# A change to a kernel

A Trainium2 kernel in Tile. Each change is traced through the code before it is run; then its result is given, and at the end why.

## The inputs

From the reference program:

~~~python
D_MODEL = 1024
BATCH = 1
SEQ = 1024
DEPTH = 2
NORM_EPS = 1e-5
N_EVEN = (DEPTH + 1) // 2
N_ODD = DEPTH // 2
POOL_WINDOWS = (2, 4, 8, 16)
N_POOL_GROUPS = len(POOL_WINDOWS)
POOL_WIDTH = D_MODEL
POOL_GC = POOL_WIDTH // N_POOL_GROUPS
CONV_WIDTH = D_MODEL
CONV_K = 3
EVEN_WIDTH = POOL_WIDTH + CONV_WIDTH
EVEN_IN = POOL_WIDTH + 3 * CONV_WIDTH + EVEN_WIDTH
HEAD_DIM = 64
N_HEADS = D_MODEL // HEAD_DIM
N_KV_HEADS = 2
GROUP = N_HEADS // N_KV_HEADS
ATTN_WIDTH = N_HEADS * HEAD_DIM
KV_WIDTH = N_KV_HEADS * HEAD_DIM
ODD_IN = ATTN_WIDTH + 2 * KV_WIDTH + ATTN_WIDTH
WINDOW = 128
Q_BLOCK = 128
ROPE_THETA = 500000.0
ROT_DIMS = HEAD_DIM // 4
kernel_name = "hybrid_pool_shortconv_swa_sink_trunk"
_first_inputs = setup_inputs
~~~

The reference program's inputs, by name, type and shape:

~~~text
x: float32 [1, 1024, 1024]
positions: int32 [1, 1024]
norm_g: float32 [2, 1024]
w_in_even: float32 [1, 1024, 6144]
w_pool: float32 [1, 4, 256, 256]
pool_scale: float32 [1, 1024]
conv_w: float32 [1, 3, 1024]
w_out_even: float32 [1, 2048, 1024]
w_in_odd: float32 [1, 1024, 2304]
b_in_odd: float32 [1, 2304]
attn_sinks: float32 [1, 16]
w_out_odd: float32 [1, 1024, 1024]
b_out_odd: float32 [1, 1024]
final_norm_g: float32 [1024]
~~~

## The kernel

This version passes the check below. Parts that the changes do not touch are left out, as marked.

~~~python
import contextlib
from fractions import Fraction
import concourse.bass as bass
import concourse.tile as tile
from concourse import mybir
from concourse.masks import make_identity
from concourse._compat import with_exitstack
F32 = mybir.dt.float32
F32R = mybir.dt.float32r
BF16 = mybir.dt.bfloat16
I32 = mybir.dt.int32
AF = mybir.ActivationFunctionType
ALU = mybir.AluOpType
AX = mybir.AxisListType
PSUM = bass.MemoryType.PSUM
P = 128
D = 1024
S = 1024
KT = D // P
NB = S // P
HALF = 512
WINDOWS = (2, 4, 8, 16)
HD = 64
NH = 16
EPS = 1e-5
NEG = -3.0e38
INV_FREQ = (1.0, 0.1939227432012558, 0.03760603070259094, 0.007292664609849453,
            0.0014142135623842478, 0.00027424818836152554, 5.3182957344688475e-05,
            1.0313385246263351e-05)
WARM = 8
W_BUFS = 9
T3_BUFS = 14
LEAD = 3
AHEAD = 6
AHEAD1 = 9
WO_FIRST = [(0, 0), (1, 0), (0, 1), (1, 1)]
WO_PLAN = {(1, 0, 0): [(0, 2)], (1, 0, 2): [(1, 2)], (1, 0, 4): [(0, 3)], (1, 0, 6): [(1, 3)]}
STEPS = (1, 3, 4, 6)
PI_DIGITS = "3.14159265358979323846264338327950288419716939937510582097494459230781640628620899"
C_G1, C_G2, C_PS, C_W0, C_W1, C_W2, C_BZ, C_BO, C_BQ = (8 * i for i in range(9))
NCOL = 72
def _turn_pieces(n, bits):
    rest = 1 / (2 * Fraction(PI_DIGITS))
    step = Fraction(1, 2) ** (bits + 2)
    out = []
    for _ in range(n):
        q = round(rest / step)
        out.append(float(q * step))
        rest -= q * step
        step /= 2 ** bits
    return out
def _sin_cos_coeffs():
    pi = Fraction(PI_DIGITS)
    s, c, fact = [], [], Fraction(1)
    for n in range(0, 16):
        if n:
            fact *= n
        t = pi ** n / fact * (-1) ** (n // 2)
        (s if n % 2 else c).append(float(t))
    return s[:7], c[:8]
@with_exitstack
def trunk(ctx, tc, x, xT, g1, pos, cols, w_in, w_pool, w_out, w_l1, b_kv, sinks, w_o, g_fin, out):
    nc = tc.nc
    mm, tr = nc.tensor.matmul, nc.tensor.transpose
    act = nc.scalar.activation
    tt, stt, ts = nc.vector.tensor_tensor, nc.vector.scalar_tensor_tensor, nc.vector.tensor_scalar
    ptt = nc.gpsimd.tensor_tensor
    const = ctx.enter_context(tc.tile_pool(name="const", bufs=1))
    h1_dram = tc.dram_tile([2, D // 32, HALF, 32], F32, name="h1_dram")
    c_dram = tc.dram_tile([AHEAD, 2, P, HALF], F32, name="c_dram")
    o_dram = tc.dram_tile([16, 2, P, HALF], F32, name="o_dram")
    c1_dram = tc.dram_tile([AHEAD1, 2, P, HALF], F32, name="c1_dram")
    q_dram = tc.dram_tile([2, HD, NH, S], F32, name="q_dram")
    z_dram = tc.dram_tile([KT, P, S], F32, name="z_dram")
    pools = {}
    turn = [0]
    def psA(name=None):
        if "l1" in pools:
            return psB()
        turn[0] += 1
        return pools["ps"].tile([P, HALF], F32, name=name or ("psA", "psD")[turn[0] % 2], bufs=2)
    def psB(dtype=F32):
        return pools["ps"].tile([P, HALF], dtype, name="psB", bufs=4)
    colt = const.tile([P, NCOL], F32, name="colt")
    ident = const.tile([P, P], F32, name="ident")
    make_identity(nc, ident)
    identr = const.tile([P, P], F32R, name="identr")
    nc.vector.tensor_copy(out=identr, in_=ident)
    ones = const.tile([P, P], F32, name="ones")
    nc.gpsimd.memset(ones, 1.0)
    onesr = const.tile([P, P], F32R, name="onesr")
    nc.vector.tensor_copy(out=onesr, in_=ones)
    warm = const.tile([P, 1], F32, name="warm")
    act(out=warm, in_=ones[:, 0:1], func=AF.Silu)
    umask = const.tile([P, 1, P], I32, name="umask")
    nc.gpsimd.memset(umask, 1)
    nc.gpsimd.affine_select(out=umask[:, 0, :], in_=umask[:, 0, :], pattern=[[1, P]],
                            compare_op=ALU.is_gt, fill=0.0, base=0, channel_multiplier=-1)
    cinv = const.tile([P, 16], F32, name="cinv")
    for i in range(16):
        nc.gpsimd.memset(cinv[:, i:i + 1], 1.0 / (i + 1))
    rcol0 = const.tile([P, NB], F32, name="rcol0")
    rcol1 = const.tile([P, NB], F32, name="rcol1")
    def col(base, i):
        return colt[:, base + i:base + i + 1]
    def rsqrt_mean(pool, out_ap, sums, n, part=None):
        v = pool.tile([P, 8], F32, name="rs_v", bufs=2)[:, :n]
        y = pool.tile([P, 8], F32, name="rs_y", bufs=2)[:, :n]
        a = pool.tile([P, 8], F32, name="rs_a", bufs=2)[:, :n]
        if n == 1:
            h = pool.tile([P, 1], F32, name="rs_h", bufs=2)
            for dst, c in ((v, 1.0), (h, -0.5)):
                ts(out=dst, in0=sums, scalar1=part, scalar2=c / D, op0=ALU.add, op1=ALU.mult)
        else:
            ts(out=v, in0=sums, scalar1=1.0 / D, scalar2=EPS, op0=ALU.mult, op1=ALU.add)
        ts(out=y.bitcast(I32), in0=v.bitcast(I32), scalar1=-0.5, scalar2=float(0x5F3759DF),
           op0=ALU.mult, op1=ALU.add)
        for it in range(3):
            if n == 1:
                stt(out=a, in0=y, scalar=h, in1=y, op0=ALU.mult, op1=ALU.mult)
            else:
                tt(out=a, in0=y, in1=y, op=ALU.mult)
                stt(out=a, in0=a, scalar=-0.5, in1=v, op0=ALU.mult, op1=ALU.mult)
            stt(out=out_ap if it == 2 else y, in0=a, scalar=1.5, in1=y, op0=ALU.add, op1=ALU.mult)
    def diag_r(rcol, s):
        r = rcol[:, 4 * s:4 * s + 4]
        rh = const.tile([P, 4], F32R, name="rh", bufs=2)
        rl = const.tile([P, 4], F32, name="rl", bufs=2)
        nc.vector.tensor_copy(out=rh, in_=r)
        tt(out=rl, in0=r, in1=rh.bitcast(F32), op=ALU.subtract)
        dg = wp.tile([P, 2, 4, P], F32R, name="W")
        for i, v in enumerate((rh.bitcast(F32), rl)):
            tt(out=dg[:, i], in0=ident.unsqueeze(1).to_broadcast([P, 4, P]),
               in1=v.unsqueeze(2).to_broadcast([P, 4, P]), op=ALU.mult)
        return dg
    def spread_r(dg, bank):
        for i in range(2):
            mm(bank, lhsT=onesr, rhs=dg[:, i], start=(i == 0), stop=(i == 1))
        return bank
    def col_sums(acc):
        bank = psB()
        for b in range(4):
            mm(bank[:, 2 * b:2 * b + 2], lhsT=acc[:, b * P:(b + 1) * P], rhs=ones[:, 0:2],
               start=True, stop=True)
        return bank[:, 0:8].rearrange("p (b x) -> p b x", x=2)[:, :, 0]
    def split(dst_h, dst_l, src, sub=tt):
        nc.scalar.copy(out=dst_h, in_=src)
        sub(out=dst_l, in0=src, in1=dst_h.bitcast(F32), op=ALU.subtract)
    def mm3(dst, parts):
        n = len(parts)
        for i, (ah, al, bh, bl) in enumerate(parts):
            mm(dst, lhsT=ah, rhs=bh, start=(i == 0), stop=False)
            mm(dst, lhsT=ah, rhs=bl, start=False, stop=False)
            mm(dst, lhsT=al, rhs=bh, start=False, stop=(i == n - 1))
    def hs(s):
        return slice(s * HALF, (s + 1) * HALF)
    cos = const.tile([P, NB, 1, 8], F32, name="cos")
    sin = const.tile([P, NB, 1, 8], F32, name="sin")
    def rope_tables(pr):
        def rt(name, dtype=F32):
            return pr.tile([P, NB, 8], dtype, name=name)
        posi = pr.tile([P, NB], I32, name="posi")
        nc.sync.dma_start(out=posi, in_=pos)
        posf = pr.tile([P, NB, 1], F32, name="posf")
        nc.vector.tensor_copy(out=posf[:, :, 0], in_=posi)
        ang = rt("ang")
        for i, f in enumerate(INV_FREQ):
            ts(out=ang[:, :, i], in0=posf[:, :, 0], scalar1=f, scalar2=None, op0=ALU.mult)
        ah, al = rt("ah", F32R), rt("al")
        nc.vector.tensor_copy(out=ah, in_=ang)
        tt(out=al, in0=ang, in1=ah.bitcast(F32), op=ALU.subtract)
        MAGIC = 1.5 * 2.0 ** 23
        tq, tr_, tf = rt("tq"), rt("tr_"), rt("tf")
        def frac(dst, src):
            ts(out=tr_, in0=src, scalar1=MAGIC, scalar2=None, op0=ALU.add)
            ts(out=tr_, in0=tr_, scalar1=-MAGIC, scalar2=None, op0=ALU.add)
            tt(out=dst, in0=src, in1=tr_, op=ALU.subtract)
        first = True
        pieces = _turn_pieces(5, 12)
        for i, c in enumerate(pieces):
            for a in ((ah.bitcast(F32), al) if i < 4 else (ah.bitcast(F32),)):
                ts(out=tq, in0=a, scalar1=c, scalar2=None, op0=ALU.mult)
                for _ in range(2 if i < 2 else 1):
                    frac(tq, tq)
                if first:
                    nc.vector.tensor_copy(out=tf, in_=tq)
                    first = False
                else:
                    tt(out=tf, in0=tf, in1=tq, op=ALU.add)
        frac(tf, tf)
# ... lines 191 to 202 left out
    sink = const.tile([P, NH], F32, name="sink")
    nsink = const.tile([P, NH], F32, name="nsink")
    bkv = const.tile([P, 256], F32, name="bkv")
    def small_loads():
        nc.sync.dma_start(out=bkv, in_=b_kv.to_broadcast([P, 256]))
        nc.sync.dma_start(out=sink, in_=sinks.to_broadcast([P, NH]))
        ts(out=nsink, in0=sink, scalar1=-1.0, scalar2=None, op0=ALU.mult)
    wp = ctx.enter_context(tc.tile_pool(name="wp", bufs=W_BUFS, side="right"))
    p0 = tc.alloc_tile_pool(name="l0", bufs=4, side="right")
    def W(shape, dtype=F32):
        return wp.tile(shape, dtype, name="W")
    def T():
        return p0.tile([P, 16 + S], F32, name="T", bufs=4)
    def t3(dtype=F32):
        return pools["t3"].tile([P, HALF], dtype, name="t3", bufs=pools.get("t3n", T3_BUFS))
    KP = [P, KT, P]
    units = [w_out[m, kh] for s in range(2) for m in range(8) for kh in range(2)]
    raws, done = [], []
    def load_to(n):
        while len(raws) < min(n, len(units)):
            raws.append(W(KP))
            nc.sync.dma_start(out=raws[-1], in_=units[len(raws) - 1])
    def split_to(n):
        load_to(n)
        while len(done) < min(n, len(units)):
            h, lo = W(KP, F32R), W(KP, F32R)
            split(h, lo, raws[len(done)])
            done.append([(h[:, k, :], lo[:, k, :]) for k in range(KT)])
    taken = [0]
    def take(ahead=1):
        i = taken[0]
        taken[0] += 1
        split_to(i + 1 + ahead)
        load_to(i + 3 + ahead)
        return done[i]
    ordered = contextlib.ExitStack()
    def order():
        ordered.enter_context(tc.manual_schedule(
            engines={mybir.EngineType.Activation, mybir.EngineType.DVE, mybir.EngineType.SP}))
    order_ = ("A11", "S2", "S1", "S3", "A12", "A22", "S4")
    class Strassen:
        def __init__(self, src, pairs, first, c_dram, bank, s1, u2, keep0):
            self.src, self.pairs, self.first, self.c_dram = src, pairs, first, c_dram
            self.bank, self.s1, self.u2, self.keep0 = bank, s1, u2, keep0
            pr = [(i, n) for j in range(0, first, 2) for n in ("A11", "A12")
                  for i in range(j, min(j + 2, first))]
            pr += [(i, n) for i in range(first) for n in order_ if n not in ("A11", "A12")]
            pr += [(i, n) for i in range(first, len(pairs)) for n in order_]
            if keep0 is False:
                for i in range(first - 1):
                    pr.remove((i, "S4"))
                    pr.insert(pr.index((i + 1, "S2")) + 1, (i, "S4"))
            self.prods, self.at = pr, {p: i for i, p in enumerate(pr)}
            self.wraw, self.wsum, self.whl, self.ops = {}, {}, {}, {}
            self.prepared, self.lead, self.made = 0, 0, {}
            self.kept, self.c_bank, self.ahead = {}, {}, {}
            self.store, self.rest, self.defer = nc.sync.dma_start, None, False
        def load_w(self, i, j):
            self.wraw[i, j] = W(KP)
            nc.sync.dma_start(out=self.wraw[i, j], in_=self.src[self.pairs[i][j]])
        def load_for(self, n):
            if n < len(self.prods):
                i, what = self.prods[n]
                if what == "A11":
                    self.load_w(i, 0)
                if i < self.first and what == "S2":
                    self.load_w(i, 0)
                    self.load_w(i, 1)
        def prepare_to(self, n):
            while self.prepared < min(n, len(self.prods)):
# ... lines 273 to 277 left out
                a11, a12 = wraw[i, 0][:, 0:4], wraw[i, 0][:, 4:8]
                if not ahead:
                    if (i, 1) not in wraw:
                        self.load_w(i, 1)
                    a21, a22 = wraw[i, 1][:, 0:4], wraw[i, 1][:, 4:8]
# ... lines 283 to 287 left out
                if what == "S4":
                    tt(out=a12, in0=a12, in1=a11, op=ALU.subtract)
                src = a11 if what in ("A11", "S2") else a12 if what in ("A12", "S4") else \
                    a21 if what == "S3" else a22 if what == "A22" else self.wsum[i]
                hl = W([P, 2, 4, P], F32R)
                split(hl[:, 0], hl[:, 1], src)
# ... lines 294 to 299 left out
                elif i + 1 < len(self.pairs):
                    if what == "A12" or i < self.first and what == "S3":
                        self.load_w(i + 1, 0)
                    if what == "A22":
                        self.load_w(i + 1, 1)
        def product(self, dst, i, what, b, start=True):
            self.prepare_to(self.at[i, what] + 1 + self.lead)
            w, x = self.whl[i, what], self.ops[b]
            for k in range(4):
                for n, (hw, hx) in enumerate(((0, 0), (0, 1), (1, 0))):
                    mm(dst, lhsT=w[:, hw, k], rhs=x[hx][:, k], start=start and k + n == 0,
                       stop=k == 3 and n == 2, skip_group_check=not start)
        def go_ahead(self, *steps):
            for st in steps:
                i, what = self.prods[len(self.ahead)]
                j = int(what == "A12")
# ... lines 316 to 318 left out
                t = self.kept[i][:, j]
                nc.scalar.copy(out=t, in_=self.c_bank[i])
                if i or not self.keep0:
                    self.store(out=self.c_dram[i, j], in_=t)
                    t = self.c_dram[i, j]
                self.ahead[i, j] = t
                self.prepare_to(min(len(self.ahead) + LEAD, 2 * self.first + 3))
                for f in st:
                    f()
        def pair(self, i, outs, c11, steps=((),) * 5, after=lambda: None):
            bank, product = self.bank, self.product
            def run(n):
                for f in steps[n]:
                    f()
            if i < self.first:
                p1, c = self.ahead[i, 0], self.ahead[i, 1]
                if i or not self.keep0:
                    p1, c = t3(), t3()
                    for j, t in enumerate((p1, c)):
                        nc.sync.dma_start(out=t, in_=self.ahead[i, j])
                c11(c)
            else:
                p1 = t3()
                b1 = bank()
                product(b1, i, "A11", "B11")
                nc.scalar.copy(out=p1, in_=b1)
            o12, o21, o22 = outs
            u2_ = self.u2(i)
            b2 = bank()
            product(b2, i, "S2", "T2")
            tt(out=u2_, in0=b2, in1=p1, op=ALU.add)
            self.finish_pair()
            run(0)
            b3 = bank()
# ... lines 353 to 366 left out
            def rest():
                product(b3, i, "S4", "B22", False)
                tt(out=o12, in0=b3, in1=u2_, op=ALU.add)
                run(4)
                after()
            if self.defer:
                self.rest = rest
            else:
                rest()
        def finish_pair(self):
            if self.rest:
                self.rest, f = None, self.rest
                f()
    def cast(o, src, ks):
        return [lambda k=k: nc.scalar.copy(out=o[0][:, k], in_=src[:, k]) for k in ks]
    def low(o, src, ks):
        return [lambda k=k: tt(out=o[1][:, k], in0=src[:, k], in1=o[0][:, k].bitcast(F32),
                               op=ALU.subtract) for k in ks]
    def combine(out, a, b, op, ks):
        return [lambda k=k: tt(out=out[:, k], in0=a[:, k], in1=b[:, k], op=op) for k in ks]
    HK = (slice(0, 2), slice(2, 4))
    def run(steps):
        for f in steps:
            f()
    ps0 = tc.alloc_tile_pool(name="ps0", bufs=8, space=PSUM)
    bp = tc.alloc_tile_pool(name="bp", bufs=1)
    def bank():
        return ps0.tile([P, HALF], F32, name="b")
    U, Z, CH, BZ = ({} for _ in range(4))
    pairs = []
    def add(d, i, m0, m1):
        d[i] = len(pairs)
        pairs.append((m0, m1))
# ... lines 400 to 408 left out
    st0 = Strassen(w_in, pairs, AHEAD, c_dram, bank,
                   lambda i: pools["t3"].tile([P, 4, P], F32, name="S1", bufs=2) if i else
# ... lines 411 to 413 left out
    for n in ("T1", "B22", "B21", "T3", "T2", "B11"):
        ops[n] = tuple([bp.tile([P, 4, HALF], F32R, name=f"{n}{'hl'[i]}") for i in range(2)])
    yp = tc.alloc_tile_pool(name="yp", bufs=1)
    xp = tc.alloc_tile_pool(name="xp", bufs=1, side="right")
    Y = {n: yp.tile([P, 4, HALF], F32, name=f"y{n}") for n in ("11", "21", "12", "22")}
    wu = const.tile([P, 128], F32, name="wu")
    nc.vector.memset(wu, 0.0)
    wu = wu.bitcast(BF16)
    def warm_up(n):
        wb = bank()
        for _ in range(n):
            mm(wb[:, 0:256], lhsT=wu[:, 0:P], rhs=wu, start=True, stop=True)
    order()
    ss = const.tile([P, NB], F32, name="ss0")
    xb = {}
    gB = W([P, D])
    def load_x(b):
        xb[b] = T()[:, 0:D] if b < 4 else xp.tile([P, D], F32, name=f"x{b}")
        nc.sync.dma_start(out=xb[b], in_=x[b * P:(b + 1) * P, :])
    def square(b):
        act(out=W([P, D], BF16), in_=xb[b], func=AF.Square, accum_out=ss[:, b:b + 1])
    def normed(b):
        stt(out=xb[b], in0=xb[b], scalar=rcol0[:, b:b + 1], in1=gB, op0=ALU.mult, op1=ALU.mult)
    def turned(b):
        s, bb = divmod(b, 4)
        for kh in range(2):
            bk = bank()
            for i in range(4):
                k = 4 * kh + i
                tr(bk[:, i * P:(i + 1) * P], xb[b][:, k * P:(k + 1) * P], ident)
            (nc.vector.tensor_copy if kh and b < 4 else nc.scalar.copy)(
                out=Y[f"{kh + 1}{s + 1}"][:, :, bb * P:(bb + 1) * P],
                in_=bk.rearrange("p (k c) -> p k c", c=P))
# ... lines 447 to 480 left out
    tp = tc.alloc_tile_pool(name="tp", bufs=1, side="right", reuse_waits="tile")
    ops["T4"] = tuple([tp.tile([P, 4, HALF], F32R, name=f"T4{'hl'[i]}") for i in range(2)])
# ... lines 483 to 493 left out
    pools["t3"] = tc.alloc_tile_pool(name="bt", bufs=1, reuse_waits="tile")
    st0.lead = LEAD
    spilled, last = [], []
    def spill(f, s, t):
        spilled.append(nc.sync.dma_start(out=o_dram[f, s], in_=t))
# ... lines 499 to 517 left out
    def parts(src):
        res = []
        for s in range(2):
            h, lo = t3(F32R), t3(F32R)
            split(h, lo, half(src, s))
            res.append((h, lo))
        return res
    def half(t, s):
        return t[:, 16 + s * HALF:16 + (s + 1) * HALF]
    def silu_(dst, src):
        act(out=dst, in_=src, func=AF.Silu)
    def z_pair(i):
        o = [[t3(), t3()], [t3(), t3()]]
        pair(i, (o[0][1], o[1][0], o[1][1]), lambda b1: silu_(o[0][0], b1))
        for d in range(2):
            for s in range(2):
                if d or s:
                    silu_(o[d][s], o[d][s])
        return o
    def load_mix(g):
        raw = W([P, 2, 256])
        nc.sync.dma_start(out=raw, in_=w_pool[g])
        hl = W([P, 2, 2, 256], F32R)
        split(hl[:, 0], hl[:, 1], raw)
        return hl
    def mix(g, o, pl):
        w = load_mix(g)
        for s in range(2):
            for d in range(2):
                f = 2 * g + d
                dst = bank()
                mm3(dst, [(w[:, 0, c, d * P:(d + 1) * P], w[:, 1, c, d * P:(d + 1) * P],
                           pl[c][s][0], pl[c][s][1]) for c in range(2)])
                stt(out=o[d][s], in0=dst, scalar=col(C_PS, f), in1=o[d][s],
                    op0=ALU.mult, op1=ALU.mult)
                spill(f, s, o[d][s])
    def u_pair(g):
        ua = [T(), T()]
        for t in ua:
            nc.gpsimd.memset(t[:, 0:16], 0.0)
        pair(U[g], (half(ua[0], 1), half(ua[1], 0), half(ua[1], 1)),
             lambda c: nc.scalar.copy(out=half(ua[0], 0), in_=c))
        return [windows(t, WINDOWS[g]) for t in ua]
    def ch_pair(j):
        c0, c1, h0, h1_ = (t3() for _ in range(4))
        pair(CH[j], (c1, h0, h1_), lambda c: nc.scalar.copy(out=c0, in_=c))
        cu = T()
        nc.gpsimd.memset(cu[:, 0:16], 0.0)
        tt(out=half(cu, 0), in0=c0, in1=h0, op=ALU.mult)
        tt(out=half(cu, 1), in0=c1, in1=h1_, op=ALU.mult)
# ... lines 568 to 574 left out
    def bz_pair(j, v):
# ... lines 576 to 579 left out
        tt(out=b1_, in0=b1_, in1=v[:, hs(1)], op=ALU.mult)
        for s, (b, z) in enumerate(((b0, z0), (b1_, z1))):
            silu_(z, z)
            if f == 15:
                last.append(T()[:, 0:HALF])
                tt(out=last[s], in0=z, in1=b, op=ALU.mult)
                continue
            tt(out=z, in0=z, in1=b, op=ALU.mult)
            spill(f, s, z)
    def gated(g, src):
        pl = [parts(t) for t in src]
        mix(g, z_pair(Z[g]), pl)
    for g in range(4):
        src = u_pair(g)
        for j in (2 * g, 2 * g + 1):
            if j % 2 and g:
                gated(g, src)
            v = ch_pair(j)
            bz_pair(j, v)
        if g == 0:
            gated(g, src)
            with tc.tile_pool(name="rope", bufs=1) as pr, tc.issue_after(spilled[-1].ins):
# ... lines 602 to 608 left out
    big = ctx.enter_context(tc.tile_pool(name="big", bufs=16, reuse_waits="tile"))
    ps = tc.alloc_tile_pool(name="ps", bufs=4, space=PSUM, reuse_waits="tile")
    pools["ps"] = ps
    def U2(dtype=F32R):
        return big.tile([P, 2, HALF], dtype, name="U")
    late = []
    r0 = tc.alloc_tile_pool(name="r0", bufs=16, reuse_waits="tile")
    def operands(s, raw):
        res = []
        for f in range(0, 16, 2):
            h, lo = U2(), U2()
            for i in range(2):
                t = raw(f + i)
                split(h[:, i, :], lo[:, i, :], t)
                res.append((h[:, i, :], lo[:, i, :]))
            if s == 0 and f == 4:
                split_to(2)
        return res
    sp_order = contextlib.ExitStack()
    sp_order.enter_context(tc.manual_schedule(engines={mybir.EngineType.SP}))
    raw0 = {15: last[0]}
    for f in range(15):
        raw0[f] = r0.tile([P, HALF], F32, name="r")
        nc.sync.dma_start(out=raw0[f], in_=o_dram[f, 0])
        if f == 7:
            load_to(2)
# ... lines 635 to 638 left out
    yp = tc.alloc_tile_pool(name="y1", bufs=1, reuse_waits="tile")
    Y = {n: yp.tile([P, 4, HALF], F32, name=f"y{n}") for n in ("11", "21", "12", "22")}
    misc = tc.alloc_tile_pool(name="misc", bufs=1, side="right", reuse_waits="tile")
    bq_ = tc.alloc_tile_pool(name="b1", bufs=1, reuse_waits="tile")
    ops1 = {n: tuple([bq_.tile([P, 4, HALF], F32R, name=f"{n}{'hl'[i]}") for i in range(2)])
            for n in ("B11", "B21")}
    def t2():
        return misc.tile([P, HALF], F32, name="t2", bufs=4)
    def T2():
        return misc.tile([P, HALF], F32, name="T", bufs=4)
    def raw1(f):
        t = misc.tile([P, HALF], F32, name="raw", bufs=6)
        nc.sync.dma_start(out=t, in_=o_dram[f, 1])
        return t
    def put_aside(s, m, h1):
        hT = T2()
        nc.vector.transpose(out=hT, in_=h1.rearrange("p (r j) -> p j r", j=16))
        nc.sync.dma_start(
            out=h1_dram[s, 4 * m:4 * m + 4].rearrange("i (r j) c -> (i r) (j c)", j=16), in_=hT)
    rrow = [None, None]
    def stats1(s, acc):
        rsqrt_mean(const, rcol1[:, 4 * s:4 * s + 4], col_sums(acc), 4)
        rrow[s] = diag_r(rcol1, s)
    def spread1(s):
        dg, rrow[s] = rrow[s], misc.tile([P, HALF], F32, name="rrow", bufs=1)
        nc.scalar.copy(out=rrow[s], in_=spread_r(dg, psB()))
    def normed1(s, y):
        rb = rrow[s].unsqueeze(1).to_broadcast([P, 2, HALF])
        return [lambda k=k: tt(out=y[:, k], in0=y[:, k], in1=rb, op=ALU.mult) for k in HK]
    acc = None
    for s in range(2):
        for m in range(8):
            xin = T2()
            nc.sync.dma_start(out=xin, in_=xT[m * P:(m + 1) * P, hs(s)])
            if s == m == 0:
                sp_order.close()
# ... lines 675 to 682 left out
            if s == 1:
                y, o = (Y["11"], ops1["B11"]) if m < 4 else (Y["21"], ops1["B21"])
                if m == 0:
                    stats1(0, acc)
# ... lines 687 to 690 left out
                elif m in (3, 6):
                    run(cast(o, y, HK) + low(o, y, HK))
            if s == 0 and m == 7:
                oHL = operands(1, raw1)
            h1 = t2()
# ... lines 696 to 699 left out
            if m == 0:
                acc = misc.tile([P, HALF], F32, name="acc", bufs=2)
                act(out=acc, in_=h1, func=AF.Square)
            else:
                act(out=xin, in_=h1, func=AF.Square)
                tt(out=acc, in0=acc, in1=xin, op=ALU.add)
            put_aside(s, m, hb)
    st1 = Strassen(w_l1, [(8, 9)] + [(2 * i, 2 * i + 1) for i in (0, 1, 2, 3, 5, 6, 7, 8)],
                   AHEAD1, c1_dram, lambda: pools["ps"].tile([P, HALF], F32, name="b"),
                   lambda i: keep.tile([P, 4, P], F32, name="S1", bufs=1), lambda i: t3(), False)
    st1.ops.update(ops1)
    st1.load_for(0)
    st1.load_for(1)
    st1.prepare_to(2)
    ps.release()
    pools["ps"] = ps = tc.alloc_tile_pool(name="ps1", bufs=4, space=PSUM, reuse_waits="tile")
    pools["l1"] = True
    y11, y12, y21, y22 = Y["11"], Y["12"], Y["21"], Y["22"]
    class Tiles:
        def __init__(self):
            self.t = [U2(), U2()]
        def __getitem__(self, ix):
            k = ix[1]
            return self.t[k.start // 2] if isinstance(k, slice) else self.t[k // 2][:, k % 2]
    o1 = st1.ops
    st1.store = nc.scalar.dma_start
    st1.go_ahead([], [lambda: stats1(1, acc)], [lambda: spread1(1)],
                 [lambda: run(normed1(1, y22) + normed1(1, y12))])
    misc.release()
    keep = ctx.enter_context(tc.tile_pool(name="keep", bufs=1, side="right", reuse_waits="tile"))
    kT = keep.tile([P, 4, S], F32R, name="kT")
    vtok = keep.tile([P, NB, P], F32, name="vtok")
    neg = keep.tile([P, 1], F32, name="neg")
    nc.gpsimd.memset(neg, NEG)
    tp = tc.alloc_tile_pool(name="tp1", bufs=1, side="right", reuse_waits="tile")
    for n in ("T2", "T1", "T3", "T4"):
        o1[n] = (Tiles(), Tiles())
    o1["B22"] = tuple([tp.tile([P, 4, HALF], F32R, name=f"B22{'hl'[i]}") for i in range(2)])
    st1.go_ahead(combine(y12, y22, y12, ALU.subtract, HK),
                 cast(o1["T3"], y12, HK) + combine(y11, y12, y11, ALU.add, HK),
                 cast(o1["T2"], y11, HK) + low(o1["T3"], y12, HK),
# ... lines 741 to 747 left out
    pools["t3"] = ctx.enter_context(tc.tile_pool(name="t3b", bufs=1, reuse_waits="tile"))
    pools["t3n"] = 14
    st1.lead = LEAD
    p1_ = tc.alloc_tile_pool(name="l1", bufs=2, reuse_waits="tile")
    kvt = {}
    st1.defer = True
    st1.pair(0, [kvt.setdefault(n, t3()) for n in ((0, 1), (1, 0), (1, 1))],
             lambda c: kvt.setdefault((0, 0), c))
    def rotary(x, n, b):
        x1, x2 = x[:, :, 0:8], x[:, :, 8:16]
        c = cos[:, b, :, :].to_broadcast([P, n, 8])
        s_ = sin[:, b, :, :].to_broadcast([P, n, 8])
        t = [p1_.tile([P, n, 8], F32, name=f"rot{i}", bufs=2) for i in range(4)]
        ptt(out=t[0], in0=x1, in1=c, op=ALU.mult)
        ptt(out=t[1], in0=x2, in1=s_, op=ALU.mult)
        ptt(out=t[2], in0=x2, in1=c, op=ALU.mult)
        ptt(out=t[3], in0=x1, in1=s_, op=ALU.mult)
        ptt(out=x1, in0=t[0], in1=t[1], op=ALU.subtract)
        ptt(out=x2, in0=t[2], in1=t[3], op=ALU.add)
    khl = {}
    def kv(b):
# ... lines 769 to 772 left out
        kk = p1_.tile([P, 2, 1, HD], F32, name="kk")
# ... lines 774 to 776 left out
        kh = p1_.tile([P, 2, 2, HD], F32R, name="kh", bufs=3)
        kl = p1_.tile([P, 2, 2, HD], F32R, name="kl", bufs=3)
        kd = kk.to_broadcast([P, 2, 2, HD])
        nc.scalar.copy(out=kh, in_=kd)
        tt(out=kl, in0=kd, in1=kh.bitcast(F32), op=ALU.subtract)
        khl[b] = (kh, kl)
    def transpose_k(b):
        kh, kl = khl.pop(b)
        bank = psB(F32R)
        for g in range(2):
            tr(bank[:, 2 * g * P:(2 * g + 1) * P], kh[:, g], identr)
            tr(bank[:, (2 * g + 1) * P:(2 * g + 2) * P], kl[:, g], identr)
        nc.scalar.copy(out=kT[:, :, b * P:(b + 1) * P],
                       in_=bank.rearrange("p (a c) -> p a c", c=P).bitcast(F32))
    tabs = []
    for i, src in enumerate((cos, sin)):
        ex = p1_.tile([P, NB, 8, NH], F32, name="ex")
        nc.gpsimd.tensor_copy(out=ex, in_=src.rearrange("p b o i -> p (b o) i").unsqueeze(3)
                              .to_broadcast([P, NB, 8, NH]))
        tab = p1_.tile([P, S], F32, name=f"tab{i}", bufs=1)
        for s in range(2):
            bk = psB()
            for bb in range(4):
                tr(bk[:, bb * P:(bb + 1) * P], ex[:, 4 * s + bb].rearrange("p i h -> p (i h)"),
                   ident)
            nc.scalar.copy(out=tab[:, hs(s)], in_=bk)
        tabs.append(tab)
    kv_steps = [lambda: kv(0), lambda: kv(1)]
    for b in range(NB):
        if b + 2 < NB:
            kv_steps.append(lambda b=b: kv(b + 2))
        kv_steps.append(lambda b=b: transpose_k(b))
    def between(n=5):
        return [[kv_steps.pop(0)] if kv_steps else [] for _ in range(n)]
    def q_store(t, s, x, biased):
        hi, lo = t3(F32R), t3()
        if biased:
            nc.scalar.copy(out=hi, in_=x)
            tt(out=lo, in0=x, in1=hi.bitcast(F32), op=ALU.subtract)
        else:
            act(out=hi, in_=x, func=AF.Identity, bias=col(C_BQ, t))
            stt(out=lo, in0=x, scalar=col(C_BQ, t), in1=hi.bitcast(F32), op0=ALU.add,
                op1=ALU.subtract)
        for j, o in enumerate((hi.bitcast(F32), lo)):
            (nc.sync if j else nc.scalar).dma_start(out=q_dram[j, 8 * t:8 * t + 8, :, hs(s)].rearrange(
                "i h c -> (i h) c"), in_=o)
    def turn_pair(s, x1, x2):
        c, sn = tabs[0][:, hs(s)], tabs[1][:, hs(s)]
        a, b, d = t3(), t3(), t3()
        stt(out=a, in0=x1, scalar=col(C_BQ, 0), in1=c, op0=ALU.add, op1=ALU.mult)
        stt(out=b, in0=x2, scalar=col(C_BQ, 1), in1=sn, op0=ALU.add, op1=ALU.mult)
        stt(out=d, in0=x2, scalar=col(C_BQ, 1), in1=c, op0=ALU.add, op1=ALU.mult)
        stt(out=x1, in0=x1, scalar=col(C_BQ, 0), in1=sn, op0=ALU.add, op1=ALU.mult)
        tt(out=a, in0=a, in1=b, op=ALU.subtract)
        tt(out=d, in0=d, in1=x1, op=ALU.add)
        q_store(0, s, a, True)
        q_store(1, s, d, True)
    def q_pair(i):
        o = {n: t3() for n in ((0, 1), (1, 0), (1, 1))}
        def done(s):
            if i:
                for j in range(2):
                    q_store(2 * i + j, s, o[j, s], False)
            else:
                kv_steps.insert(2 + 4 * s, lambda: turn_pair(s, o[0, s], o[1, s]))
        steps = between()
        steps[3].append(lambda: done(0))
        st1.pair(1 + i, [o[0, 1], o[1, 0], o[1, 1]], lambda c: o.setdefault((0, 0), c), steps,
                 lambda: done(1))
    for i in range(4):
        q_pair(i)
    for f in kv_steps:
        f()
    p1_.release()
    pe = ctx.enter_context(tc.tile_pool(name="pe", bufs=2, reuse_waits="tile"))
    woH, woL = [None] * 16, [None] * 16
    wo_raw = {}
    def fetch_wo(n, k2):
        wo_raw[n, k2] = W([P, 2, HALF])
        nc.sync.dma_start(out=wo_raw[n, k2], in_=w_o[n, k2])
    def load_wo(n, k2):
        if (n, k2) not in wo_raw:
            fetch_wo(n, k2)
        raw = wo_raw[n, k2]
        h, lo = U2(), U2()
        split(h, lo, raw)
        for i in range(2):
            woH[8 * n + 2 * k2 + i], woL[8 * n + 2 * k2 + i] = h[:, i], lo[:, i]
    def t4(dtype=F32):
        return t3(dtype).rearrange("p (h c) -> p h c", c=P)
    qraw = {}
    def load_q(b, js):
        if (b, js) not in qraw and b < NB:
            qraw[b, js] = [t4(), t4()]
            for g, raw in enumerate(qraw[b, js]):
                h = 8 * g + 4 * js
                nc.sync.dma_start(out=raw, in_=q_dram[:, :, h:h + 4, b * P:(b + 1) * P].rearrange(
                    "a d h c -> (a d) h c"))
    def queries(b, js):
        load_q(b, js)
        load_q(*((b, 1) if js == 0 else (b + 1, 0)))
        res = []
        for raw in qraw.pop((b, js)):
            t = pe.tile([P, HALF], F32R, name="qT", bufs=4)
            nc.scalar.copy(out=t, in_=raw.rearrange("p h c -> p (h c)"))
            res.append(t)
        return res
    pts = {}
    def scores(b, js, qT):
        cols_ = slice(8 * js, 8 * js + 8)
        smax = pe.tile([P, 8], F32, name="smax")
        den = pe.tile([P, 8], F32, name="den")
        res = [pe.tile([P, 4, P], F32, name=f"pt{js}", bufs=2) for _ in range(2)]
        um = umask.to_broadcast([P, 2, P])
        def pair(g, i2):
            bank = psB()
            bv = bank.rearrange("p (h c) -> p h c", c=256)
            at = 4 * g + 2 * i2
            for i in range(2):
                lq = qT[g][:, (2 * i2 + i) * P:(2 * i2 + i + 1) * P]
                lo, dst = (0, bv[:, i, P:256]) if b == 0 else ((b - 1) * P, bv[:, i, :])
                mm(dst, lhsT=lq, rhs=kT[:, 2 * g, lo:(b + 1) * P], start=True, stop=False)
                mm(dst, lhsT=lq, rhs=kT[:, 2 * g + 1, lo:(b + 1) * P], start=False, stop=True)
            if b == 0:
                nc.vector.copy_predicated(out=bv[:, :, P:256], mask=um,
                                          data=neg.unsqueeze(1).to_broadcast([P, 2, P]))
            else:
                nc.vector.copy_predicated(out=bv[:, :, P:256], mask=um, data=bv[:, :, 0:P])
            m = smax[:, at:at + 2]
            nc.vector.tensor_reduce(out=m, in_=bv[:, :, P:256], axis=AX.X, op=ALU.max)
            stt(out=m, in0=m, scalar=-0.125, in1=nsink[:, 8 * js + at:8 * js + at + 2],
                op0=ALU.mult, op1=ALU.min)
            for i in range(2):
                act(
                    out=res[g][:, 2 * i2 + i, :], in_=bv[:, i, P:256], func=AF.Exp, scale=0.125,
                    bias=smax[:, at + i:at + i + 1], accum_out=den[:, at + i:at + i + 1])
        def norm():
            es = pe.tile([P, 8], F32, name="es")
            tt(out=es, in0=sink[:, cols_], in1=smax, op=ALU.add)
            act(out=es, in_=es, func=AF.Exp)
            tt(out=es, in0=den, in1=es, op=ALU.add)
            nc.vector.reciprocal(out=es, in_=es)
            for g in range(2):
                ptt(out=res[g], in0=res[g],
                    in1=es[:, 4 * g:4 * g + 4].unsqueeze(2).to_broadcast([P, 4, P]), op=ALU.mult)
        def last():
            pair(1, 1)
            norm()
        return res, [lambda: pair(0, 0), lambda: pair(0, 1), lambda: pair(1, 0), last]
    z_out = []
    def gates():
        for at_, s_, c in z_out:
            act(out=c, in_=c, func=AF.Silu, bias=col(C_BZ, at_))
        for at_, s_, c in z_out:
            nc.scalar.dma_start(out=z_dram[at_, :, hs(s_)], in_=c)
        z_out.clear()
    def z_pair(i, steps):
        o = {n: t3() for n in ((0, 1), (1, 0), (1, 1))}
        def most():
            z_out.extend((2 * i + j, s_, o[j, s_]) for j, s_ in ((0, 0), (1, 1), (1, 0)))
            gates()
        steps[3].append(most)
        st1.pair(5 + i, [o[0, 1], o[1, 0], o[1, 1]], lambda c: o.setdefault((0, 0), c), steps,
                 lambda: z_out.append((2 * i, 1, o[0, 1])))
    vp = {}
    def values(b):
        t = pe.tile([P, 4, HD], F32R, name="vp", bufs=3)
        v = vtok[:, b, :].rearrange("p (g d) -> p g d", d=HD)
        split(t[:, 0::3, :], t[:, 1:3, :], v)
        vp[b] = t
    def probs(b, js):
        terms = []
        for g in range(2):
            bank = psB()
            for i in range(4):
                tr(bank[:, i * P:(i + 1) * P], pts[b, js][g][:, i, :], ident)
            curH, curL = t4(F32R), t4(F32R)
            split(curH, curL, bank.rearrange("p (h c) -> p h c", c=P))
            if b:
                prvH, prvL = t4(F32R), t4(F32R)
                for a, t in ((prvH, curH), (prvL, curL)):
                    nc.gpsimd.affine_select(out=a, in_=t.bitcast(F32), pattern=[[0, 4], [-1, P]],
                                            compare_op=ALU.is_gt, fill=0.0, base=0,
                                            channel_multiplier=1)
                    nc.gpsimd.affine_select(out=t, in_=t.bitcast(F32), pattern=[[0, 4], [1, P]],
                                            compare_op=ALU.is_ge, fill=0.0, base=0,
                                            channel_multiplier=-1)
                terms.append((vp[b - 1], g, prvH, prvL))
            terms.append((vp[b], g, curH, curL))
        return terms
    def attend(b, js, terms):
        dst = []
        for g in range(2):
            bank = psA("psA")
            ops = [(v[:, 2 * g:2 * g + 2, :].rearrange("p a d -> p (a d)"), p)
                   for v, gg, h, lo in terms if gg == g for p in (h, lo)]
            for i, (v, p) in enumerate(ops):
                mm(bank, lhsT=v, rhs=p, start=(i == 0), stop=(i == len(ops) - 1))
            dst.append(bank.rearrange("p (j c) -> p j c", c=P))
        low, at, zt = t4(), t4(), t4()
        nc.sync.dma_start(out=zt, in_=z_dram[4 * js:4 * js + 4, :, b * P:(b + 1) * P].rearrange(
            "m p c -> p m c"))
        for g in range(2):
            own, other = slice(g * HD, (g + 1) * HD), slice((1 - g) * HD, (2 - g) * HD)
            nc.scalar.copy(out=low[own], in_=dst[g][other])
            tt(out=at[own], in0=dst[g][own], in1=low[own], op=ALU.add)
        tt(out=at, in0=at, in1=zt, op=ALU.mult)
        aH = pe.tile([P, 4, P], F32R, name="aH", bufs=3)
        aL = pe.tile([P, 4, P], F32R, name="aL", bufs=3)
        split(aH, aL, at)
        return aH, aL
    def weights_at(*at):
        for n, k2 in WO_PLAN.get(at, ()):
            load_wo(n, k2)
    def project(b, js, a, dst, parts, between, summed):
        for i in range(len(parts) * 4):
            n, c = parts[i // 4]
            kk = i % 4
            k = 4 * js + kk
            if i in STEPS and between:
                between.pop(0)()
            weights_at(b, js, i)
            o = dst[i // 4]
            mm(o, lhsT=a[0][:, kk, :], rhs=woH[8 * n + k][:, c], start=(k == 0), stop=False)
            mm(o, lhsT=a[0][:, kk, :], rhs=woL[8 * n + k][:, c], start=False, stop=False)
            mm(o, lhsT=a[1][:, kk, :], rhs=woH[8 * n + k][:, c], start=False, stop=(k == KT - 1))
            if js and kk == 3:
                summed(i // 4, slice(n * HALF + c.start, n * HALF + c.stop))
    def finish(b, h2, ss):
        r = pe.tile([P, 1], F32, name="rfin")
        if b == NB - 1:
            rsqrt_mean(const, r, ss[:, 2:3], 1, ss[:, 0:1])
            ts(out=h2[:, hs(1)], in0=h2[:, hs(1)], scalar1=r, scalar2=None, op0=ALU.mult)
            act(out=h2[:, hs(0)], in_=h2[:, hs(0)], func=AF.Copy, scale=r)
            for n in (1, 0):
                nc.sync.dma_start(out=out[b * P:(b + 1) * P, hs(n)], in_=h2[:, hs(n)])
            return
        rsqrt_mean(const, r, ss[:, 1:2], 1, ss[:, 0:1])
        act(out=h2, in_=h2, func=AF.Copy, scale=r)
        nc.scalar.dma_start(out=out[b * P:(b + 1) * P, :], in_=h2)
    halves = [(0, slice(0, HALF)), (1, slice(0, HALF))]
    thirds = [(0, slice(0, HALF)), (1, slice(0, 256)), (1, slice(256, HALF))]
    prev, terms = [], {}
    for js in range(2):
        pts[0, js], steps = scores(0, js, queries(0, js))
        z_pair(js, [[]] + [[f] for f in steps])
    values(0)
    for js in range(2):
        qT = queries(1, js)
        terms = probs(0, js)
        pts[1, js], steps = scores(1, js, qT)
        steps = [[]] + [[f] for f in steps]
        if js:
            for i, a_ in enumerate(WO_FIRST):
                steps[min(2 + i // 2, 4)].append(lambda a_=a_: fetch_wo(*a_))
        z_pair(2 + js, steps)
        if js:
            st1.finish_pair()
            gates()
        prev.append(attend(0, js, terms))
    tp.release()
    ps.release()
    pools["ps"] = ctx.enter_context(tc.tile_pool(name="ps2", bufs=4, space=PSUM,
                                                 reuse_waits="tile"))
    del pools["l1"]
    end = ctx.enter_context(tc.tile_pool(name="end", bufs=1, side="right", reuse_waits="tile"))
    gfin = end.tile([P, D], F32, name="gfin")
    nc.sync.dma_start(out=gfin, in_=g_fin.to_broadcast([P, D]))
    for n, k2 in WO_FIRST:
        load_wo(n, k2)
    for b in range(1, NB + 1):
        last = b == NB
        if not last:
            values(b)
        a, dst = [], []
        def summed(i, c):
            junk = dst[i]
            tt(out=h2[:, c], in0=dst[i], in1=h2[:, c], op=ALU.add)
            act(out=junk, in_=h2[:, c], func=AF.Square, accum_out=ss[:, i:i + 1])
            if i == 0:
                ts(out=ss[:, 0:1], in0=ss[:, 0:1], scalar1=D * EPS, scalar2=None, op0=ALU.add)
            ptt(out=h2[:, c], in0=h2[:, c], in1=gfin[:, c], op=ALU.mult)
            if last and i == 1:
                tt(out=ss[:, 0:1], in0=ss[:, 0:1], in1=ss[:, 1:2], op=ALU.add)
        for js in range(2):
            steps = []
            if js == 0:
                h2 = W([P, D])
                sb, bb = divmod(b - 1, 4)
                nc.sync.dma_start(
                    out=h2.rearrange("p (f c) -> p f c", c=32),
                    in_=h1_dram[sb, :, bb * P:(bb + 1) * P, :].rearrange("f p c -> p f c"))
                ss = pe.tile([P, 3], F32, name="ss")
            if b + 1 < NB:
                qT = queries(b + 1, js)
            if not last:
                terms = probs(b, js)
            if b + 1 < NB:
                pts[b + 1, js], steps = scores(b + 1, js, qT)
            if js == 0:
                dst = [psA("psD") for _ in range(2)]
                if last:
                    dst = [dst[0], dst[1][:, 0:256], psB()[:, 0:256]]
            project(b, js, prev[js], dst, thirds if last else halves, steps, summed)
            for f in steps:
                f()
            if not last:
                a.append(attend(b, js, terms))
        finish(b - 1, h2, ss)
        prev = a
def tile_trunk(tc, *args):
    with tc.manual_schedule(engines={mybir.EngineType.PE}):
        trunk(tc, *args)
def kernel(**inputs):
# ... lines 1091 to 1095 left out
    def stationary(w):
        k, n = w.shape
        return f(w.reshape(k // P, P, n // P, P).transpose(2, 1, 0, 3))
    def cols(v):
        return v.reshape(-1, P).T
# ... lines 1101 to 1104 left out
    arrays = {
        "x": f(a["x"][0]),
        "xT": f(a["x"][0].T),
        "g1": f(a["norm_g"][0][None]),
        "pos": f(a["positions"].reshape(NB, P).T),
        "cols": f(np.concatenate(
            [cols(a["norm_g"][0]), cols(a["norm_g"][1]), cols(a["pool_scale"][0])]
# ... lines 1112 to 1125 left out
    args = [nc.dram_tensor(k, v.shape, mybir.dt.from_np(v.dtype), kind="ExternalInput").ap()
            for k, v in arrays.items()]
    o = nc.dram_tensor("out", (S, D), F32, kind="ExternalOutput").ap()
# ... lines 1129 to 1133 left out
~~~

## The check

Each version is built for the chip and then run in the instruction-level simulator with its race detector on. The run must end, and the outputs must be finite and agree with the reference within bounds. A version can fail by a data race, a semaphore race, a deadlock, NaN or inf, wrong values, a read of memory that it has not written, or a refusal by the build. The simulator fills memory that was never written with NaN and refuses most reads of bytes that still belong to an earlier tile. Tile gives a tile its slot at its first write; tiles of one tag take their slots in the order in which the code first writes them, while other ready work may be reordered; a deadlock over slots is found when the kernel is built. The race detector takes semaphore waits and drains, with what follows from them, as order. Queue order serves between TensorE's matmuls and transposes, except in the row-tile case below; on another engine it does not order a compute instruction's write after an earlier compute instruction's read, whatever the distance. It also counts as data races, when nothing orders them, two engines on one PSUM bank and 32-partition quadrant, reads included; two matmuls from different row tiles of one tiling mode into one bank and quadrant; and two Pool instructions in which different Q7 cores both read or both write the same 16 partitions, the cores being counted from each operand's start partition. A wait on an engine's compute instruction covers its earlier compute instructions. Most reads of SBUF or PSUM bytes last written under another tensor's name are refused, padding included.

## Change 1, to the kernel above

~~~diff
--- before.py
+++ after.py
@@ -29,6 +29,7 @@
             1.0313385246263351e-05)
 WARM = 8
 W_BUFS = 9
+QT_BUFS = 6
 T3_BUFS = 14
 LEAD = 3
 AHEAD = 6
@@ -864,23 +865,18 @@
             woH[8 * n + 2 * k2 + i], woL[8 * n + 2 * k2 + i] = h[:, i], lo[:, i]
     def t4(dtype=F32):
         return t3(dtype).rearrange("p (h c) -> p h c", c=P)
-    qraw = {}
+    qTs = {}
     def load_q(b, js):
-        if (b, js) not in qraw and b < NB:
-            qraw[b, js] = [t4(), t4()]
-            for g, raw in enumerate(qraw[b, js]):
+        if (b, js) not in qTs and b < NB:
+            qTs[b, js] = [pe.tile([P, HALF], F32R, name="qT", bufs=QT_BUFS) for _ in range(2)]
+            for g, t in enumerate(qTs[b, js]):
                 h = 8 * g + 4 * js
-                nc.sync.dma_start(out=raw, in_=q_dram[:, :, h:h + 4, b * P:(b + 1) * P].rearrange(
-                    "a d h c -> (a d) h c"))
+                nc.gpsimd.dma_start(out=t.rearrange("p (h c) -> p h c", c=P), in_=q_dram[
+                    :, :, h:h + 4, b * P:(b + 1) * P].rearrange("a d h c -> (a d) h c"))
     def queries(b, js):
         load_q(b, js)
         load_q(*((b, 1) if js == 0 else (b + 1, 0)))
-        res = []
-        for raw in qraw.pop((b, js)):
-            t = pe.tile([P, HALF], F32R, name="qT", bufs=4)
-            nc.scalar.copy(out=t, in_=raw.rearrange("p h c -> p (h c)"))
-            res.append(t)
-        return res
+        return qTs.pop((b, js))
     pts = {}
     def scores(b, js, qT):
         cols_ = slice(8 * js, 8 * js + 8)
@@ -1017,23 +1013,26 @@
     halves = [(0, slice(0, HALF)), (1, slice(0, HALF))]
     thirds = [(0, slice(0, HALF)), (1, slice(0, 256)), (1, slice(256, HALF))]
     prev, terms = [], {}
+    z_pair(0, [[] for _ in range(5)])
+    steps = [[]]
     for js in range(2):
-        pts[0, js], steps = scores(0, js, queries(0, js))
-        z_pair(js, [[]] + [[f] for f in steps])
+        pts[0, js], fs = scores(0, js, queries(0, js))
+        steps += [[f] for f in fs]
     values(0)
+    z_pair(1, [steps[0], steps[1] + steps[5], steps[2] + steps[6], steps[3] + steps[7],
+               steps[4] + steps[8]])
     for js in range(2):
         qT = queries(1, js)
-        terms = probs(0, js)
-        pts[1, js], steps = scores(1, js, qT)
-        steps = [[]] + [[f] for f in steps]
+        terms = {}
+        pts[1, js], fs = scores(1, js, qT)
+        steps = [[f] for f in fs] + [[lambda js=js, t=terms: prev.append(attend(0, js, t[0]))]]
+        steps[0 if js else 2].append(lambda js=js, t=terms: t.setdefault(0, probs(0, js)))
         if js:
             for i, a_ in enumerate(WO_FIRST):
                 steps[min(2 + i // 2, 4)].append(lambda a_=a_: fetch_wo(*a_))
         z_pair(2 + js, steps)
-        if js:
-            st1.finish_pair()
-            gates()
-        prev.append(attend(0, js, terms))
+    st1.finish_pair()
+    gates()
     tp.release()
     ps.release()
     pools["ps"] = ctx.enter_context(tc.tile_pool(name="ps2", bufs=4, space=PSUM,
~~~

### Trace

1. Hunks in order.
 - `QT_BUFS = 6` is a new constant, used by pool `pe`.
 - `load_q` and `queries`: the two t3 raw tiles and the ACT copy into "qT" (4 slots) go. One Pool-queue DMA now writes "qT" (6 slots, F32R) straight from `q_dram`.
 - Layer-1 schedule: `z_pair(0)` runs without scores. The steps of both `scores(0, js)` are merged into `z_pair(1)`. `probs(0, js)` and `attend(0, js)` become steps of `z_pair(2 + js)`, and the final `finish_pair`/`gates` move out of the loop. Tags touched include qT, pt0, pt1, smax, den, es, t3, psB, aH, aL; DRAM `z_dram`, `q_dram`.

2. Is the new DMA legal? The source is `q_dram` F32 and the destination is F32R. The Trainium skill's DMA page says a float32r destination always casts and that casting needs the GpSimd queue; the line is `nc.gpsimd.dma_start`. The shapes are unchanged: (a d)=128 partitions, h=4, c=128, last dim contiguous in 512-byte runs. That gives 512 runs, with partitions in dim 0. The old copy wrote F32R from F32, so the value is again the rounded one, for both the hi and lo halves. The matmul operand `qT[g][:, ...]` keeps its type and shape. This closes.

3. Who writes `q_dram` before it is read? Blocks 0 to 3 need columns of s=0. `done(0)` sits in `steps[3]` of each q pair, and pair 0's turn_pair runs from `kv_steps`, emptied by the `kv_steps.pop(0)` in `between`. All of it is traced before `queries(0, 0)`. The s=1 stores of q pair 3 come in the `finish_pair` inside `z_pair(0)`, long before block 4. Tile tracks the accesses and makes the waits.

4. Does qT deadlock? Tiles by first write: (0,0) is 1-2, (0,1) is 3-4, (1,0) is 5-6. `queries(0,0)` loads the first four and `queries(0,1)` adds (1,0), filling six slots. `queries(1,0)` then issues (1,1), which needs two free slots. The last readers of (0,0) are in `steps[4]` of `z_pair(1)`; with `st1.defer = True` that runs in the `finish_pair` inside `z_pair(2)`, traced after the load. If the load took a slot that those readers hold, it would wait. Do those readers need the load? The PE order is S2 of z_pair(2), S4 of z_pair(1), then `pair(1, 1)` of (0,0) and of (0,1). None reads (1,1), and other ready work may pass the waiting DMA. (2,0) then needs two more slots, free by the end of that same finish. In the loop at b=1, `queries(2,0)` loads (2,1) into the slots of (1,0), whose steps ended in z_pair(2). At b=6, `queries(7,1)` asks for (8,0), refused by `b < NB`. No cycle.

5. pt0 has two slots. `scores(1,0)` puts `pair(0,0)` in `steps[0]`, but `probs(0,0)`, which reads the old pt0 tiles, is now in `steps[2]`. Exp into the new res[0] must wait for later-traced transposes. Count psB (4 slots): pair(0,0) holds bank 1, pair(0,1) bank 2, pair(1,0) bank 3, probs g=0 takes bank 4. Its transposes read `pts[0,0][0]`, written earlier. That frees one pt0 slot, Exp for res[0] runs, and banks 1 and 2 come free. Probs g=1 takes one of them, its transposes free the other pt0 slot, and bank 3 drains. The Strassen products between use tag "b", four other banks, and need no Exp. It just fits.

6. Is ACT held in program order at these Exps? `order()` opens a manual schedule for ACT; its close is in lines left out. A separate `sp_order` opens later for SP alone, pointing to an earlier close, but the printed lines do not prove it.

7. js=1: `steps[0]` holds pair(0,0) of (1,1) and then probs(0,1). One bank is held and one serves g=0, whose transposes free pt1. Fine.

8. smax, den (two slots): in z_pair(1) two score sets are open. The third set starts in run(0) of z_pair(2), after `finish_pair` has run both `last` steps. es is short-lived.

9. Indices: `steps` has 1+4+4=9 entries, so `steps[8]` exists. For z_pair(2+js) there are 4+1=5 lists, enough for run(4) and `steps[3].append(most)`. The lambdas bind js and t as defaults, so each attend gets its own terms.

10. `z_dram` for attend(0,0): rows 0-3, columns 0-127. `most` of z_pair(0) and z_pair(1) stores (2i,0) and (2i+1,0) through `gates`; both precede. attend(0,1) reads rows 4-7: z_pair(3)'s `most` is in steps[3] and attend in steps[4], run by the final `finish_pair`. `after` appends (6, s=1), and the last `gates()` stores it. `prev` receives js=0 and then js=1.

11. t3 (14 slots): a pair uses p1, c, u2 and three outputs. At attend(0,0) there are four terms, u2 and o12 of pair 2, p1, c and u2 of pair 3, and three attend tiles: 12. The other outputs of pair 2 were flushed by `most`. With probs(0,1), attend(0,0)'s terms are already being released. The old raw q tiles no longer take slots here.

12. attend in run(4) takes two psB banks through `psA`, since "l1" is still in pools; `ps.release()` comes later. aH and aL hold two tiles of three. vp[0] is written by `values(0)` before z_pair(1).

13. Space: qT grows by 4096 bytes. With `pe` open, per partition:
 - const visible about 5600
 - wp 36864
 - keep 16384+4096+32+2048=22560
 - tp1 16384
 - big 65536
 - t3b 28672
 - pe 12288+8192+192+3072+12288+128=36160

 The sum is 211776. The limit is 224-16, about 208 KiB or about 212,800 bytes, leaving about 1,000 bytes. After `tp.release()` gfin needs only 4096. Unprinted const tiles or an unreleased pool could break this; y1, b1, r0 and l0 must already be released, and no printed line does so. The printed total fits.

14. Pool neighbours: the DMA's write to qT and the PE reads get Tile's waits. The removed ACT copy carried the DMA wait to PE; the matmul now waits on the DMA directly.

15. Weighing: no certain fault was found. The riskiest access is the Exp write to pt0 ahead of probs(0,0), closed by `psB` having `bufs=4`; the tight space sum comes next. The forecast is that the version passes, with build-time space or slot deadlock as the leading alternatives.

Verdict before the run: it passes the check (chance of passing: 75 in 100).

### Result

The version passed the check. It also gave the right result on a Trainium2 chip.

## Why change 1 passed

A near version produced NaN or inf:

~~~text
NonfiniteError: z_dram_67 has 32768 nan elements, 50%
~~~

From that version to this one:

~~~diff
--- before.py
+++ after.py
@@ -30,4 +30,5 @@
 WARM = 8
 W_BUFS = 9
+QT_BUFS = 6
 T3_BUFS = 14
 LEAD = 3
@@ -865,21 +866,16 @@
     def t4(dtype=F32):
         return t3(dtype).rearrange("p (h c) -> p h c", c=P)
-    qraw = {}
+    qTs = {}
     def load_q(b, js):
-        if (b, js) not in qraw and b < NB:
-            qraw[b, js] = [t4(), t4()]
-            for g, raw in enumerate(qraw[b, js]):
+        if (b, js) not in qTs and b < NB:
+            qTs[b, js] = [pe.tile([P, HALF], F32R, name="qT", bufs=QT_BUFS) for _ in range(2)]
+            for g, t in enumerate(qTs[b, js]):
                 h = 8 * g + 4 * js
-                nc.sync.dma_start(out=raw, in_=q_dram[:, :, h:h + 4, b * P:(b + 1) * P].rearrange(
-                    "a d h c -> (a d) h c"))
+                nc.gpsimd.dma_start(out=t.rearrange("p (h c) -> p h c", c=P), in_=q_dram[
+                    :, :, h:h + 4, b * P:(b + 1) * P].rearrange("a d h c -> (a d) h c"))
     def queries(b, js):
         load_q(b, js)
         load_q(*((b, 1) if js == 0 else (b + 1, 0)))
-        res = []
-        for raw in qraw.pop((b, js)):
-            t = pe.tile([P, HALF], F32R, name="qT", bufs=4)
-            nc.scalar.copy(out=t, in_=raw.rearrange("p h c -> p (h c)"))
-            res.append(t)
-        return res
+        return qTs.pop((b, js))
     pts = {}
     def scores(b, js, qT):
@@ -1030,6 +1026,6 @@
         terms = {}
         pts[1, js], fs = scores(1, js, qT)
-        steps = [[lambda: terms.setdefault(0, probs(0, js))]] + [[f] for f in fs]
-        steps[3].append(lambda: prev.append(attend(0, js, terms[0])))
+        steps = [[f] for f in fs] + [[lambda js=js, t=terms: prev.append(attend(0, js, t[0]))]]
+        steps[0 if js else 2].append(lambda js=js, t=terms: t.setdefault(0, probs(0, js)))
         if js:
             for i, a_ in enumerate(WO_FIRST):
~~~

The tightest ordering is trace before data: `attend(0, js, ...)` reads `z_dram[4 * js:4 * js + 4, :, b * P:(b + 1) * P]`, and only writes already traced can be ordered before that read. For js=1 these are rows 4 to 7, and rows 6 and 7 are stored by `most` of `z_pair(3)`, which runs `gates()`.

The near version put attend on `steps[3]` first; `z_pair` then did `steps[3].append(most)`, so attend was traced ahead of the stores. Of the 4 x 128 x 128 = 65536 elements read, rows 6 and 7 are 32768, exactly the message's 50%. For js=0 rows 0 to 3 were already stored.

Here attend is the sole entry of the fifth list, `steps[4]`. `rest` runs it through `run(4)`, deferred to the next `finish_pair()`; for js=1 that is the final one. `most` has by then stored the s=0 halves of rows 6 and 7. The call of `run(3)` is left out, but the count fits it. Before the change, attend stood after `z_pair` had returned.

The rule comes from the code's order and the message: Tile makes waits for accesses it has traced, and a read of float DRAM scratch traced before its first writer can find unwritten NaN.

The trace in hindsight. The forecast was right. Step 10 decided it: "`most` is in steps[3] and attend in steps[4]" is the line whose loss gave the NaN, although step 15 named pt0 as riskiest. Recounted: 12 t3 tiles in step 11, and 36160 and 211776 bytes with about 1,000 left in step 13. Step 6 rested on the left-out close of `order()`, and step 13 on left-out const tiles and pool releases; the pass settles that the build finds space and no slot deadlock, without showing the margin.

To carry over. When a read of a DRAM scratch tensor is moved into a list of step callbacks, write out the final order of each list, including what the callee appends later, and check that every row read is stored by a callback traced earlier.
